# A change to a kernel

A Trainium2 kernel in raw Bass. Each change is traced through the code before it is run; then its result is given, and at the end why.

## The inputs

From the reference program:

~~~python
D_MODEL = 1024
BATCH = 1
SEQ = 256
DEPTH = 1
D_CONV = D_MODEL
CONV_W = 3
N_HEADS = 8
HEAD_DIM = 128
D_ATTN = N_HEADS * HEAD_DIM
MOBA_BLOCK = 256
MOBA_TOPK = 3
Q_CHUNK = 64
D_FF = 2816
EPS = 1e-6
D_IN = 3 * D_CONV + 3 * D_ATTN + 2 * D_MODEL
kernel_name = "hybrid_conv_moba_gated_block"
_drawn_inputs = setup_inputs
def setup_inputs(seed: int = 0) -> dict:
    key = jax.random.key(seed)
    ks = jax.random.split(key, 16)
    nrm = lambda k, shape, fan_in: jax.random.normal(k, shape, jnp.float32) * (fan_in ** -0.5)
    return {
        "x": jax.random.normal(ks[0], (BATCH, SEQ, D_MODEL), jnp.float32),
        "norm_mix": 1.0 + 0.02 * jax.random.normal(ks[1], (D_MODEL,), jnp.float32),
        "w_in": nrm(ks[2], (D_MODEL, D_IN), D_MODEL),
        "conv_a_w": nrm(ks[3], (CONV_W, D_CONV), CONV_W),
        "q_norm": 1.0 + 0.02 * jax.random.normal(ks[4], (HEAD_DIM,), jnp.float32),
        "k_norm": 1.0 + 0.02 * jax.random.normal(ks[5], (HEAD_DIM,), jnp.float32),
        "w_out_a": nrm(ks[6], (D_CONV, D_MODEL), D_CONV),
        "w_out_b": nrm(ks[7], (D_ATTN, D_MODEL), D_ATTN),
        "w_o": nrm(ks[8], (D_MODEL, D_MODEL), D_MODEL),
        "norm_ffn": 1.0 + 0.02 * jax.random.normal(ks[9], (D_MODEL,), jnp.float32),
        "w_up": nrm(ks[10], (D_MODEL, 2 * D_FF), D_MODEL),
        "ffn_conv_w": nrm(ks[11], (CONV_W, 2 * D_FF), CONV_W),
        "ffn_conv_b": 0.02 * jax.random.normal(ks[12], (2 * D_FF,), jnp.float32),
        "w_down": nrm(ks[13], (D_FF, D_MODEL), D_FF),
    }
def setup_inputs(seed=0):
    import zlib
    import numpy as np
    out = dict(_drawn_inputs(seed))
    spreads = {}
    factors = {'norm_mix': 2.795,
     'q_norm': 8.0,
     'k_norm': 21.909,
     'norm_ffn': 12.246,
     'ffn_conv_b': 12.455}
    for name, (base, spread) in spreads.items():
        noise = np.random.default_rng([zlib.crc32(name.encode()), seed]).standard_normal(out[name].shape)
        drawn = base * np.exp(spread * noise) if base else spread * noise
        out[name] = __import__('jax').numpy.asarray(drawn.astype(out[name].dtype))
    for name, factor in factors.items():
        out[name] = (out[name] * factor).astype(out[name].dtype)
    return out
~~~

## The kernel

This version passes the check below. Parts that the changes do not touch are left out, as marked.

~~~python
from contextlib import ExitStack
import concourse.bass as bass
from concourse import mybir
F32 = mybir.dt.float32
F32R = mybir.dt.float32r
BF16 = mybir.dt.bfloat16
ALU = mybir.AluOpType
ACT = mybir.ActivationFunctionType
AX_X = mybir.AxisListType.X
P = 128
SEQ = 256
TT = SEQ // P
D = 1024
KT = D // P
HEADS = 8
DFF = 2816
FT = DFF // P
EPS = 1e-6
SCALE = float(P) ** -0.5
# ... lines 20 to 25 stand in the diff
PAIRS = FT // 2
PC_CONV_A = 0
PC_QN = PC_CONV_A + KT * 3
PC_KN = PC_QN + 1
PC_FW = PC_KN + 1
PC_FB = PC_FW + FT * 2 * 3
PC_NM = PC_FB + FT * 2
PC_ALL = PC_NM + KT
def build(nc, x, norm_ffn, params, stream, out):
    ctx = ExitStack()
    with ctx:
        def sb(name, shape, dt=F32):
            return ctx.enter_context(nc.sbuf_tensor(name, shape, dt))
        def sem(name):
            return ctx.enter_context(nc.semaphore(name))
        raw = sb("raw", [P, SLOTS, UNIT])
        w_hi = sb("w_hi", [P, SLOTS, UNIT], F32R)
        w_lo = sb("w_lo", [P, SLOTS, UNIT], F32R)
        acts = sb("acts", [P, 3, 2, KT, SEQ], F32R)
        x_tok = sb("x_tok", [P, TT, D])
        qkv = sb("qkv", [P, 3, TT, D])
        gates = sb("gates", [P, 2, KT, SEQ])
        prm = sb("prm", [P, PC_ALL])
        ident = sb("ident", [P, P])
# ... lines 50 to 53 left out
        r_row = sb("r_row", [P, SEQ])
        qkT = sb("qkT", [P, 2, 2, SEQ])
# ... lines 56 to 64 left out
        half = sb("half", [P, 2 * TT * HEADS])
        mx = sb("mx", [P, 2, 2])
# ... lines 67 to 73 left out
        xn_feat = qflat[:, 4096:6144].rearrange("p (k t) -> p k t", k=KT)
# ... lines 75 to 78 left out
        hg_tok = qflat[:, 0:2048].rearrange("p (t d) -> p t d", t=TT)
        g_ffn = qflat[:, 2048:3072]
        junk_h = gflat[:, 2048:4096].rearrange("p (t c d) -> p t c d", t=TT, c=2)
        y_up = gflat[:, 0:1024].rearrange("p (u g t) -> p u g t", u=2, g=2)
        silu_g = gflat[:, 1024:1536].rearrange("p (u t) -> p u t", u=2)
        up_sc = qflat[:, 3072:4096].rearrange("p (u g t) -> p u g t", u=2, g=2)
        s_pair = gflat[:, 1536:2048].rearrange("p (u t) -> p u t", u=2)
        out_tok = qflat[:, 4096:6144].rearrange("p (t d) -> p t d", t=TT)
        banks = [ctx.enter_context(nc.psum_tensor(f"bank{i}", [P, 512], F32)) for i in range(8)]
        zb = banks[0:4]
        qkT_ps, score_ps, probsT_ps, o_ps = banks[4:8]
# ... lines 90 to 100 stand in the diff
        zeroed, ident_ready, half_ready = sem("zeroed"), sem("ident_ready"), sem("half_ready")
        x_turned, xT_hi, xT_ready = sem("x_turned"), sem("xT_hi"), sem("xT_ready")
        x_squared, x_rms_step, x_rms = sem("x_squared"), sem("x_rms_step"), sem("x_rms")
        xn_ready, xn_hi, xn_split = sem("xn_ready"), sem("xn_hi"), sem("xn_split")
        diag_ready, r_broadcast, r_row_ready = sem("diag_ready"), sem("r_broadcast"), sem("r_row_ready")
        h_added, h_squared, h_rms_step, h_rms = sem("h_added"), sem("h_squared"), sem("h_rms_step"), sem("h_rms")
        hg_ready, h_turned, hT_hi, hT_ready = sem("hg_ready"), sem("h_turned"), sem("hT_hi"), sem("hT_ready")
        qkv_copied, qk_squared, ssq_ready = sem("qkv_copied"), sem("qk_squared"), sem("ssq_ready")
        qk_rms_step, qk_rms = sem("qk_rms_step"), sem("qk_rms")
        qk_normed, qk_turned, qkT_ready = sem("qk_normed"), sem("qk_turned"), sem("qkT_ready")
        scores_ready, max_found, negmax_ready = sem("scores_ready"), sem("max_found"), sem("negmax_ready")
        exp_done, sums_inverted, probs_ready = sem("exp_done"), sem("sums_inverted"), sem("probs_ready")
        probs_turned, probsT_ready, o_ready = sem("probs_turned"), sem("probsT_ready"), sem("o_ready")
        o_hi, branch_split = sem("o_hi"), sem("branch_split")
        gate_copied, feat_taken = sem("gate_copied"), sem("feat_taken")
        gates_ready, conv_step = sem("gates_ready"), sem("conv_step")
        a_hi, m_sum, m_hi, m_ready = sem("a_hi"), sem("m_sum"), sem("m_hi"), sem("m_ready")
        wo_ready = sem("wo_ready")
        up_scaled, up_tap2, up_tap1, up_conv = sem("up_scaled"), sem("up_tap2"), sem("up_tap1"), sem("up_conv")
        silu_ready, s_product, s_hi, s_ready = sem("silu_ready"), sem("s_product"), sem("s_hi"), sem("s_ready")
# ... lines 121 to 139 stand in the diff
                    sp.dma_start(raw[:, s, :], unit_at(i * SLOTS + s)).then_inc(raw_landed[s], 16)
            sp.wait_ge(feat_taken, U_OUTB - U_C)
            sp.dma_start(g_ffn, norm_ffn.to_broadcast([P, D])).then_inc(gffn_landed, 16)
            def load_ffn(slot, unit, split_before):
                sp.wait_ge(lo_ready, split_before)
# ... lines 145 to 158 stand in the diff
            pool.memset(ident_bf[:], 0.0).then_inc(zeroed, 1)
            pool.memset(mask_bf[:], 0.0).then_inc(zeroed, 1)
            pool.memset(ones[:], 1.0)
            pool.memset(half[:], -0.5).then_inc(half_ready, 1)
            pool.wait_ge(zeroed, 3)
            for m in (ident, ident_bf):
# ... lines 165 to 168 left out
            pool.wait_ge(half_ready, 1)
            for t in range(TT):
                pool.wait_ge(x_squared, t + 1)
                pool.tensor_scalar(sst[:, t:t + 1], ssx[:, t:t + 1], 1.0 / D, EPS, ALU.mult, ALU.add).then_inc(x_rms_step, 1)
                pool.wait_ge(x_rms_step, t + 1)
                pool.tensor_tensor(rx[:, t:t + 1], sst[:, t:t + 1], half[:, 0:1], ALU.pow).then_inc(x_rms, 1)
            pool.wait_ge(ssq_ready, 4)
            pool.tensor_scalar(rqk[:], ssq[:], 1.0 / P, EPS, ALU.mult, ALU.add).then_inc(qk_rms_step, 1)
            pool.wait_ge(qk_rms_step, 1)
# ... lines 178 to 184 stand in the diff
                pool.wait_ge(h_rms_step, 2 * t + 2)
                pool.tensor_tensor(rh[:, t:t + 1], sst[:, t:t + 1], half[:, 0:1], ALU.pow).then_inc(h_rms, 1)
        @block.scalar
        def _(act):
            def split_hi(slot, landed, count, used=None):
                act.wait_ge(landed[slot], count)
                if used is not None:
                    act.wait_ge(weights_used, used)
                act.activation(w_hi[:, slot, :], raw[:, slot, :], ACT.Copy).then_inc(hi_ready, 1)
            def split_ahead(slot, i):
# ... lines 195 to 234 stand in the diff
                            if not squares:
                                done.then_inc(qkv_copied, 1)
                        if squares:
                            for t in range(TT):
                                act.activation(sq_tmp[:, t, :], zb[2 * c + t][:], ACT.Square,
                                               scale=rx[:, t:t + 1]).then_inc(qk_squared, 1)
# ... lines 241 to 258 stand in the diff
                act.wait_ge(negmax_ready, u + 1)
                if u >= 2:
                    act.wait_ge(probs_turned, u - 1)
                act.activation(probs[:, par, 0:2, :], score_ps[:, 0:SEQ].rearrange("p (a k) -> p a k", a=2), ACT.Exp,
                               bias=negmx[:, par, 0:1], scale=SCALE, accum_out=psums[:, par, 0:1])
                act.activation(probs[:, par, 2, :], score_ps[:, SEQ:SEQ + P], ACT.Exp,
                               bias=negmx[:, par, 1:2], scale=SCALE, accum_out=psums[:, par, 1:2]).then_inc(exp_done, 1)
                act.wait_ge(weights_used, n + 1)
                act.activation(gates[:, u // 4, 2 * (u % 4):2 * (u % 4) + 2, :], bank_pair(zb[n % 4]),
                               ACT.Copy).then_inc(gate_copied, 1)
            for n in range(U_C, U_B):
# ... lines 270 to 274 left out
            for u in range(4):
                n = U_B + u
                split_step(n - 1)
                act.wait_ge(feat_taken, n + 1 - U_C)
                act.activation(acts[:, 1, 0, 2 * u:2 * u + 2, :], a_feat[:, 2 * u:2 * u + 2, :], ACT.Copy).then_inc(a_hi, 1)
            for n in range(U_OUTB, U_OUTA):
                split_step(n - 1)
            split_step(U_OUTA - 1)
            for u in range(4):
# ... lines 284 to 322 stand in the diff
                if used is not None:
                    act.wait_ge(weights_used, used)
                act.activation(acts[:, region, 0, 0:2, :], s_pair, ACT.Copy).then_inc(s_hi, 1)
            split_hi(0, ffn_landed, 32, 45)
            tap2(0, 0)
            split_hi(1, ffn_landed, 32, 46)
# ... lines 329 to 356 stand in the diff
        def _(dve):
            def split_lo(slot, count):
# ... lines 359 to 379 stand in the diff
                    ins = dve.tensor_scalar(diag[:, t, :], ident[:], r[:, t:t + 1], None, ALU.mult)
                ins.then_inc(diag_ready, 1)
            def take_r_row(which, count):
                dve.wait_ge(r_broadcast, count)
                dve.tensor_copy(r_row[:], r_ps[which][:, 0:SEQ]).then_inc(r_row_ready, 1)
# ... lines 385 to 409 stand in the diff
                        c = s // 2
                        dve.wait_ge(qk_squared, i * 4 + (2 * c + 2))
                        dve.tensor_reduce(ssq[:, :, bass.ds(i, 1), 4 * c:4 * c + 4].rearrange("p t s h -> p t (s h)"),
# ... lines 413 to 428 stand in the diff
                dve.wait_ge(probs_turned, h + 1)
                if h >= 2:
                    dve.wait_ge(o_ready, h - 1)
                dve.tensor_copy(probsT[:, par, :, :], probsT_ps[:, 0:3 * P].rearrange("p (a q) -> p a q", a=3)).then_inc(probsT_ready, 1)
            def attention_out(h):
                dve.wait_ge(o_ready, h + 1)
                dve.tensor_copy(acts[:, 0, 0, h, :], o_ps[:, 0:SEQ]).then_inc(o_hi, 1)
                dve.wait_ge(o_hi, h + 1)
                dve.tensor_tensor(acts[:, 0, 1, h, :], o_ps[:, 0:SEQ], acts[:, 0, 0, h, :].bitcast(F32),
                                  ALU.subtract).then_inc(branch_split, 1)
            for u in range(HEADS):
                par = u % 2
# ... lines 441 to 511 left out
            for u in range(4):
                n = U_OUTA + u
                two = slice(2 * u, 2 * u + 2)
                dve.wait_ge(weights_used, n + 1)
                dve.tensor_tensor(u_feat[:, two, :], bank_pair(zb[n % 4]), gates[:, 0, two, :], ALU.mult).then_inc(feat_taken, 1)
                dve.wait_ge(feat_taken, n + 1 - U_C)
                dve.tensor_tensor(br_feat[:, two, :], u_feat[:, two, :], br_feat[:, two, :], ALU.add).then_inc(m_sum, 1)
                if u < 3:
                    split_lo(n % SLOTS, n + 5)
                dve.wait_ge(m_hi, u + 1)
# ... lines 522 to 576 stand in the diff
                dve.tensor_tensor(acts[:, 0, 1, 0:2, :], s_pair, acts[:, 0, 0, 0:2, :].bitcast(F32),
                                  ALU.subtract).then_inc(s_ready, 1)
            scale_up(0, 0)
            split_lo(0, 49)
            taps(0, 0)
            scale_up(1, 0)
            split_lo(1, 50)
# ... lines 584 to 586 left out
            split_lo(2, 51)
            hidden(1, 2)
            hidden_lo(1)
            taps(0, 1)
# ... lines 591 to 612 stand in the diff
                hidden(u, j * 2 + u + 1)
                dve.wait_ge(s_hi, PAIRS + u)
                dve.tensor_tensor(acts[:, 2, 1, u, :], s_pair[:, u, :], acts[:, 2, 0, u, :].bitcast(F32),
                                  ALU.subtract).then_inc(s_ready, 1)
            for t in range(TT):
                for c in range(2):
                    part = slice(c * 512, (c + 1) * 512)
                    dve.wait_ge(down_ready, 2 * t + c + 1)
                    dve.tensor_tensor(out_tok[:, t, part], zb[2 * t + c][:], x_tok[:, t, part], ALU.add).then_inc(out_ready, 1)
        @block.tensor
        def _(pe):
            def three_pass(out_, st, mv, start, stop):
                pe.matmul(out_, st(0), mv(0), start=start, stop=False)
                pe.matmul(out_, st(0), mv(1), start=False, stop=False)
# ... lines 627 to 634 stand in the diff
                        lambda h: acts[:, region, h, k, :] if isinstance(region, int) else
                        acts[:, bass.ds(region, 1), h, k, :].rearrange("p a t -> p (a t)"),
                        k == 0, k == KT - 1)
                return last
            def token_product(slot, k, t, bank, region):
                return three_pass(bank[:], lambda h: acts[:, region, h, k, t * P:(t + 1) * P],
                                  lambda h: weights(h, slot)[:, (k % 4) * 512:(k % 4 + 1) * 512], k == 0, k == KT - 1)
            def broadcast(which, count):
                pe.wait_ge(diag_ready, count)
# ... lines 644 to 676 stand in the diff
                qkv_section(i, False)
            pe.wait_ge(xn_split, 1)
            def turn_qk(h):
                pe.wait_ge(qk_normed, h + 1)
                if h:
                    pe.wait_ge(qkT_ready, h)
                for s in range(2):
                    for t in range(TT):
                        last = pe.transpose(qkT_ps[:, s * SEQ + t * P:s * SEQ + (t + 1) * P],
                                            qkv[:, s, t, h * P:(h + 1) * P], ident[:])
# ... lines 687 to 729 left out
            def feature_section(i, first_unit, region):
                for s in range(SLOTS):
                    pe.wait_ge(lo_ready, i * SLOTS + (first_unit + s + 1))
                    pe.wait_ge(feat_taken, i * SLOTS + (first_unit + s + 1 - U_X))
                    feature_tile(s, 0, zb[s], region)
                    feature_tile(s, 1, zb[s], region).then_inc(weights_used, 1)
            with pe.Fori(0, 2) as i:
                feature_section(i, U_X, 2)
# ... lines 738 to 773 stand in the diff
                return three_pass(zb[2 * t + c][:], lambda h: acts[:, region, h, kk, t * P:(t + 1) * P],
                                  lambda h: weights(h, slot)[:, kk * D + c * 512:kk * D + (c + 1) * 512], start, stop)
            def down(split, pairs, start=False):
                pe.wait_ge(lo_ready, split)
                pe.wait_ge(s_ready, pairs)
                for t in range(TT):
                    for c in range(2):
# ... lines 781 to 799 stand in the diff
                    for c in range(2):
                        last = down_part(3, kk, t, c, 2, False, kk == 1)
                        if kk:
                            last.then_inc(down_ready, 1)
def weight_stream(w_in, w_out_a, w_out_b, w_o, w_up, w_down):
    import numpy as np
    def token(w):
        return w.reshape(2, 4, P, 2, 512).transpose(3, 0, 2, 1, 4).reshape(4, P, UNIT)
    def feature(w):
        return w.reshape(KT, P, 4, 256).transpose(2, 1, 0, 3).reshape(4, P, UNIT)
    b, c, x, q, k, v, ga, gb = (w_in[:, i * D:(i + 1) * D] for i in range(8))
    up = w_up.reshape(KT, P, 2, FT, P).transpose(3, 1, 0, 2, 4).reshape(FT, P, UNIT)
    down = w_down.reshape(PAIRS, 2, P, D).transpose(0, 2, 1, 3).reshape(PAIRS, P, UNIT)
# ... lines 813 to 842 left out
~~~

## The check

Each version is built for the chip and then run in the instruction-level simulator with its race detector on. The run must end, and the outputs must be finite and agree with the reference within bounds. A version can fail by a data race, a semaphore race, a deadlock, NaN or inf, wrong values, a read of memory that it has not written, or a refusal by the build. The simulator fills memory that was never written with NaN and refuses most reads of bytes that still belong to an earlier tile.

## Change 1, to the kernel above

~~~diff
--- before.py
+++ after.py
@@ -20,6 +20,7 @@
 MASKED = -3.0e38
 UNIT = 2048
 SLOTS = 4
+QUARTERS = 12
 SEC_V, SEC_GA, SEC_C, SEC_X, SEC_OUTB, SEC_WO = 2, 3, 5, 6, 8, 10
 U_GA, U_C, U_X, U_B, U_OUTB, U_OUTA, U_WO = 12, 20, 24, 28, 32, 36, 40
 U_FFN = 44
@@ -90,11 +91,11 @@
         tb = banks[4:8]
         r_ps = {"x": banks[3], "h": banks[7]}
         upb = banks[4:6]
-        x_landed = [sem(f"x_landed{t}") for t in range(TT)]
+        x_landed = [[sem(f"x_landed{t}_{c}") for c in range(2)] for t in range(TT)]
         gffn_landed, prm_landed = sem("gffn_landed"), sem("prm_landed")
-        first_landed = [sem(f"first_landed{c}") for c in range(3)]
-        first_hi, first_lo = sem("first_hi"), sem("first_lo")
         raw_landed = [sem(f"raw_landed{s}") for s in range(SLOTS)]
+        quarter_landed = [raw_landed[q // 4] if q % 4 == 3 else sem(f"quarter_landed{q}") for q in range(QUARTERS)]
+        quarter_hi, quarter_lo = sem("quarter_hi"), sem("quarter_lo")
         ffn_landed = [sem(f"ffn_landed{s}") for s in range(SLOTS)]
         out_stored = sem("out_stored")
         hi_ready, lo_ready, weights_used = sem("hi_ready"), sem("lo_ready"), sem("weights_used")
@@ -121,19 +122,29 @@
         down_ready, out_ready = sem("down_ready"), sem("out_ready")
         def bank_pair(b):
             return b[:].rearrange("p (a t) -> p a t", a=2)
+        def quarter(q):
+            return slice(q % 4 * UNIT // 4, (q % 4 + 1) * UNIT // 4)
+        def quarter_count(q):
+            return q - q // 4 + 1
         block = ctx.enter_context(nc.Block())
         @block.sync
         def _(sp):
             def unit_at(n):
                 return stream[bass.ds(n, 1), :, :].rearrange("a p n -> (a p) n")
             sp.dma_start(prm[:], params).then_inc(prm_landed, 16)
-            for t in range(TT):
-                sp.dma_start(x_tok[:, t, :], x[t * P:(t + 1) * P, :]).then_inc(x_landed[t], 16)
-            for c in range(4):
-                part = slice(c * 512, (c + 1) * 512)
-                sp.dma_start(raw[:, 0, part], stream[0, :, part]).then_inc((first_landed + [raw_landed[0]])[c], 16)
-            for s in range(1, SLOTS):
-                sp.dma_start(raw[:, s, :], stream[s, :, :]).then_inc(raw_landed[s], 16)
+            def load_x(c):
+                cols = slice(c * D // 2, (c + 1) * D // 2)
+                for t in range(TT):
+                    sp.dma_start(x_tok[:, t, cols], x[t * P:(t + 1) * P, cols]).then_inc(x_landed[t][c], 16)
+            def load_quarter(q):
+                sp.dma_start(raw[:, q // 4, quarter(q)], stream[q // 4, :, quarter(q)]).then_inc(quarter_landed[q], 16)
+            load_x(0)
+            load_quarter(0)
+            load_quarter(1)
+            load_x(1)
+            for q in range(2, QUARTERS):
+                load_quarter(q)
+            sp.dma_start(raw[:, 3, :], stream[3, :, :]).then_inc(raw_landed[3], 16)
             with sp.Fori(1, U_FFN // SLOTS) as i:
                 for s in range(SLOTS):
                     sp.wait_ge(lo_ready, i * SLOTS + (s + 1 - SLOTS))
@@ -145,14 +156,16 @@
                 sp.dma_start(raw[:, slot, :], unit).then_inc(ffn_landed[slot], 16)
             for slot, pos, before in ((0, 44, 41), (1, 45, 42), (2, 46, 43), (3, 47, 44), (0, 48, 45)):
                 load_ffn(slot, stream[pos, :, :], before)
+            load_ffn(3, stream[U_FFN + 3 * PAIRS - 1, :, :], 48)
             with sp.Fori(2, PAIRS) as j:
                 for n, slot in enumerate((1, 2, 0)):
-                    load_ffn(slot, unit_at(j * 3 + (U_FFN - 1 + n)), j * 3 + (U_FFN - 3 + n))
-            load_ffn(3, stream[U_FFN + 3 * PAIRS - 1, :, :], 48)
+                    load_ffn(slot, unit_at(j * 3 + (U_FFN - 1 + n)), j * 3 + (U_FFN - 2 + n))
             for t in range(TT):
-                sp.wait_ge(out_ready, 2 * (t + 1))
-                sp.dma_start(out[t * P:(t + 1) * P, :], out_tok[:, t, :]).then_inc(out_stored, 16)
-            sp.wait_ge(out_stored, 16 * TT)
+                for c in range(2):
+                    part = slice(c * 512, (c + 1) * 512)
+                    sp.wait_ge(out_ready, 2 * t + c + 1)
+                    sp.dma_start(out[t * P:(t + 1) * P, part], out_tok[:, t, part]).then_inc(out_stored, 16)
+            sp.wait_ge(out_stored, 16 * 2 * TT)
         @block.gpsimd
         def _(pool):
             pool.memset(ident[:], 0.0).then_inc(zeroed, 1)
@@ -178,7 +191,7 @@
             pool.tensor_tensor(rqk[:].rearrange("p t s h -> p (t s h)"), rqk[:].rearrange("p t s h -> p (t s h)"),
                                half[:], ALU.pow).then_inc(qk_rms, 1)
             for t in range(TT):
-                pool.wait_ge(h_squared, 2 * (t + 1))
+                pool.wait_ge(h_squared, TT + t + 1)
                 pool.tensor_tensor(rh[:, t:t + 1], ssh[:, t, 0:1], ssh[:, t, 1:2], ALU.add).then_inc(h_rms_step, 1)
                 pool.wait_ge(h_rms_step, 2 * t + 1)
                 pool.tensor_scalar(sst[:, t:t + 1], rh[:, t:t + 1], 1.0 / D, EPS, ALU.mult, ALU.add).then_inc(h_rms_step, 1)
@@ -195,40 +208,42 @@
                 split_hi(slot, raw_landed, i * 16 + 16, i * SLOTS + (slot + 1 - SLOTS))
             def split_step(n):
                 split_ahead(n % SLOTS, n // SLOTS + 1)
-            def xT_hi_part(b):
+            def quarter_hi_part(q):
+                act.wait_ge(quarter_landed[q], 16)
+                act.activation(w_hi[:, q // 4, quarter(q)], raw[:, q // 4, quarter(q)],
+                               ACT.Copy).then_inc(hi_ready if q % 4 == 3 else quarter_hi, 1)
+            act.wait_ge(half_ready, 1)
+            act.activation(mx[:, 0, :], half[:, 0:2], ACT.Copy)
+            act.wait_ge(prm_landed, 16)
+            for b in range(4):
                 act.wait_ge(x_turned, b + 1)
                 for k in (2 * b, 2 * b + 1):
                     ins = act.activation(acts[:, 1, 0, k, :], tb[b][:, (k % 2) * SEQ:(k % 2 + 1) * SEQ], ACT.Copy,
                                          scale=prm[:, PC_NM + k:PC_NM + k + 1])
                 ins.then_inc(xT_hi, 1)
-            def first_hi_part(c):
-                part = slice(c * 512, (c + 1) * 512)
-                act.wait_ge((first_landed + [raw_landed[0]])[c], 16)
-                act.activation(w_hi[:, 0, part], raw[:, 0, part], ACT.Copy).then_inc(first_hi if c < 3 else hi_ready, 1)
-            act.wait_ge(prm_landed, 16)
-            xT_hi_part(0)
-            first_hi_part(0)
-            first_hi_part(1)
-            xT_hi_part(1)
-            first_hi_part(2)
-            first_hi_part(3)
-            xT_hi_part(2)
-            xT_hi_part(3)
-            split_hi(1, raw_landed, 16)
+                quarter_hi_part(2 * b)
+                quarter_hi_part(2 * b + 1)
             for t in range(TT):
-                act.wait_ge(x_landed[t], 16)
+                for c in range(2):
+                    act.wait_ge(x_landed[t][c], 16)
                 if t:
                     act.wait_ge(x_squared, t)
                 act.activation(junk_x, x_tok[:, t, :], ACT.Square, accum_out=ssx[:, t:t + 1]).then_inc(x_squared, 1)
-            split_hi(2, raw_landed, 16)
+            for q in range(KT, QUARTERS):
+                quarter_hi_part(q)
             split_hi(3, raw_landed, 16)
-            act.wait_ge(xn_ready, 1)
-            act.activation(acts[:, 2, 0, :, :], xn_feat, ACT.Copy).then_inc(xn_hi, 1)
             def qkv_section(i, squares):
                 for s in range(SLOTS):
+                    if not squares and s == 0:
+                        act.wait_ge(xn_ready, 1)
+                        act.activation(acts[:, 2, 0, :, :], xn_feat, ACT.Copy).then_inc(xn_hi, 1)
+                    if not squares and s == 3:
+                        take_qkT(0)
                     if s % 2:
                         c = s // 2
                         act.wait_ge(weights_used, i * SLOTS + (s + 1))
+                        if not squares and c == 0:
+                            act.wait_ge(xn_split, 1)
                         for t in range(TT):
                             done = act.activation(qkv[:, bass.ds(i, 1), t, c * 512:(c + 1) * 512].rearrange("p a d -> p (a d)"),
                                                   zb[2 * c + t][:], ACT.Copy, scale=rx[:, t:t + 1])
@@ -241,18 +256,21 @@
                     split_ahead(s, i + 1)
                     if s % 2 and squares:
                         act.wait_ge(ssq_ready, i * 2 + (c + 1))
+            def take_qkT(u):
+                act.wait_ge(qk_turned, u + 1)
+                if u >= 2:
+                    act.wait_ge(scores_ready, u - 1)
+                act.activation(qkT[:, u % 2, 0, :], qkT_ps[:, 0:SEQ], ACT.Copy, scale=prm[:, PC_QN:PC_QN + 1])
+                act.activation(qkT[:, u % 2, 1, :], qkT_ps[:, SEQ:2 * SEQ], ACT.Copy,
+                               scale=prm[:, PC_KN:PC_KN + 1]).then_inc(qkT_ready, 1)
             act.wait_ge(x_rms, TT)
             with act.Fori(0, SEC_V) as i:
                 qkv_section(i, True)
             qkv_section(SEC_V, False)
             for u in range(HEADS):
                 par = u % 2
-                act.wait_ge(qk_turned, u + 1)
-                if u >= 2:
-                    act.wait_ge(scores_ready, u - 1)
-                act.activation(qkT[:, par, 0, :], qkT_ps[:, 0:SEQ], ACT.Copy, scale=prm[:, PC_QN:PC_QN + 1])
-                act.activation(qkT[:, par, 1, :], qkT_ps[:, SEQ:2 * SEQ], ACT.Copy,
-                               scale=prm[:, PC_KN:PC_KN + 1]).then_inc(qkT_ready, 1)
+                if u:
+                    take_qkT(u)
                 n = U_GA + u
                 if u:
                     split_step(n - 1)
@@ -284,39 +302,39 @@
                 split_step(U_OUTA + u)
                 act.wait_ge(m_sum, u + 1)
                 act.activation(acts[:, 2, 0, 2 * u:2 * u + 2, :], br_feat[:, 2 * u:2 * u + 2, :], ACT.Copy).then_inc(m_hi, 1)
-            def h_squares(t, c):
-                act.wait_ge(h_added, 2 * t + c + 1)
+            def h_squares(b):
+                c, t = divmod(b, 2)
+                act.wait_ge(h_added, b + 1)
                 act.activation(junk_h[:, t, c, :], x_tok[:, t, c * 512:(c + 1) * 512], ACT.Square,
                                accum_out=ssh[:, t, c:c + 1]).then_inc(h_squared, 1)
             def hT_hi_part(b):
+                c, t = divmod(b, 2)
                 act.wait_ge(h_turned, b + 1)
-                t, k4 = b // 2, 4 * (b % 2)
-                act.activation(acts[:, 1, 0, k4:k4 + 4, t * P:(t + 1) * P], tb[b][:].rearrange("p (k t) -> p k t", k=4),
+                act.activation(acts[:, 1, 0, 4 * c:4 * c + 4, t * P:(t + 1) * P], tb[b][:].rearrange("p (k t) -> p k t", k=4),
                                ACT.Copy).then_inc(hT_hi, 1)
-            h_squares(0, 0)
-            h_squares(0, 1)
+            h_squares(0)
+            h_squares(1)
             hT_hi_part(0)
-            split_hi(0, ffn_landed, 16, 41)
+            split_hi(0, ffn_landed, 16, 42)
+            split_hi(1, ffn_landed, 16, 42)
+            h_squares(2)
             hT_hi_part(1)
-            h_squares(1, 0)
-            split_hi(1, ffn_landed, 16, 42)
             hT_hi_part(2)
             hT_hi_part(3)
-            h_squares(1, 1)
-            split_hi(2, ffn_landed, 16, 43)
+            h_squares(3)
+            split_hi(2, ffn_landed, 16, 44)
             split_hi(3, ffn_landed, 16, 44)
             def tap2(u, j):
-                act.wait_ge(up_scaled, j * 2 + (u + 1))
-                if not (isinstance(j, int) and j == 0):
-                    act.wait_ge(s_product, j * 2 + (u - 1))
                 for g in range(2):
+                    act.wait_ge(up_scaled, j * 4 + (2 * u + g + 1))
+                    if g == 0 and not (isinstance(j, int) and j == 0):
+                        act.wait_ge(s_product, j * 2 + (u - 1))
                     col = j * 4 + (2 * u + g)
-                    ins = act.activation(y_up[:, u, g, :], up_sc[:, u, g, :], ACT.Identity,
-                                         scale=prm[:, bass.ds(col * 3 + (PC_FW + 2), 1)],
-                                         bias=prm[:, bass.ds(col + PC_FB, 1)])
-                ins.then_inc(up_tap2, 1)
-            def silu(u, done):
-                act.wait_ge(up_conv, done)
+                    act.activation(y_up[:, u, g, :], up_sc[:, u, g, :], ACT.Identity,
+                                   scale=prm[:, bass.ds(col * 3 + (PC_FW + 2), 1)],
+                                   bias=prm[:, bass.ds(col + PC_FB, 1)]).then_inc(up_tap2, 1)
+            def silu(u, halves):
+                act.wait_ge(up_conv, halves)
                 act.activation(silu_g[:, u, :], y_up[:, u, 0, :], ACT.Silu).then_inc(silu_ready, 1)
             def hidden_hi(tiles, used, region=0):
                 act.wait_ge(s_product, tiles)
@@ -329,28 +347,28 @@
             silu(0, 1)
             tap2(1, 0)
             split_hi(2, ffn_landed, 32, 47)
-            silu(1, 2)
+            silu(1, 3)
             hidden_hi(2, None)
             tap2(0, 1)
-            silu(0, 3)
+            silu(0, 5)
             tap2(1, 1)
+            split_hi(3, ffn_landed, 32, 48)
             with act.Fori(2, PAIRS - 1) as j:
                 split_hi(0, ffn_landed, j * 16 + 16, j * 3 + (U_FFN - 1))
-                silu(1, j * 2)
+                silu(1, j * 4 - 1)
                 hidden_hi(j * 2, j * 3 + (U_FFN - 1))
                 split_hi(1, ffn_landed, j * 16 + 16, j * 3 + U_FFN)
                 tap2(0, j)
                 split_hi(2, ffn_landed, j * 16 + 16, j * 3 + (U_FFN + 1))
-                silu(0, j * 2 + 1)
+                silu(0, j * 4 + 1)
                 tap2(1, j)
             j = PAIRS - 1
             split_hi(0, ffn_landed, j * 16 + 16, j * 3 + (U_FFN - 1))
-            silu(1, j * 2)
+            silu(1, j * 4 - 1)
             hidden_hi(j * 2, j * 3 + (U_FFN - 1))
-            split_hi(3, ffn_landed, 32)
             for u in range(2):
                 tap2(u, j)
-                silu(u, j * 2 + u + 1)
+                silu(u, j * 4 + 2 * u + 1)
                 act.wait_ge(s_product, j * 2 + u + 1)
                 act.activation(acts[:, 2, 0, u, :], s_pair[:, u, :], ACT.Copy).then_inc(s_hi, 1)
         @block.vector
@@ -359,21 +377,14 @@
                 dve.wait_ge(hi_ready, count)
                 dve.tensor_tensor(w_lo[:, slot, :], raw[:, slot, :], w_hi[:, slot, :].bitcast(F32),
                                   ALU.subtract).then_inc(lo_ready, 1)
-            def xT_lo_part(b):
-                dve.wait_ge(xT_hi, b + 1)
-                for k in (2 * b, 2 * b + 1):
-                    ins = dve.scalar_tensor_tensor(out=acts[:, 1, 1, k, :], in0=tb[b][:, (k % 2) * SEQ:(k % 2 + 1) * SEQ],
-                                                   scalar=prm[:, PC_NM + k:PC_NM + k + 1],
-                                                   in1=acts[:, 1, 0, k, :].bitcast(F32), op0=ALU.mult, op1=ALU.subtract)
-                ins.then_inc(xT_ready, 1)
-            def first_lo_part(c):
-                part = slice(c * 512, (c + 1) * 512)
-                if c < 3:
-                    dve.wait_ge(first_hi, c + 1)
+            def quarter_lo_part(q):
+                if q % 4 == 3:
+                    dve.wait_ge(hi_ready, q // 4 + 1)
                 else:
-                    dve.wait_ge(hi_ready, 1)
-                dve.tensor_tensor(w_lo[:, 0, part], raw[:, 0, part], w_hi[:, 0, part].bitcast(F32),
-                                  ALU.subtract).then_inc(first_lo if c < 3 else lo_ready, 1)
+                    dve.wait_ge(quarter_hi, quarter_count(q))
+                dve.tensor_tensor(w_lo[:, q // 4, quarter(q)], raw[:, q // 4, quarter(q)],
+                                  w_hi[:, q // 4, quarter(q)].bitcast(F32), ALU.subtract).then_inc(
+                                      lo_ready if q % 4 == 3 else quarter_lo, 1)
             def broadcast_rms(r, rms):
                 dve.wait_ge(rms, TT)
                 for t in range(TT):
@@ -385,25 +396,24 @@
                 dve.wait_ge(r_row_ready, count)
             dve.wait_ge(prm_landed, 16)
             dve.wait_ge(ident_ready, 3)
-            xT_lo_part(0)
-            first_lo_part(0)
-            first_lo_part(1)
-            xT_lo_part(1)
-            first_lo_part(2)
-            first_lo_part(3)
-            xT_lo_part(2)
-            xT_lo_part(3)
-            split_lo(1, 2)
+            for b in range(4):
+                dve.wait_ge(xT_hi, b + 1)
+                for k in (2 * b, 2 * b + 1):
+                    dve.scalar_tensor_tensor(out=acts[:, 1, 1, k, :], in0=tb[b][:, (k % 2) * SEQ:(k % 2 + 1) * SEQ],
+                                             scalar=prm[:, PC_NM + k:PC_NM + k + 1], in1=acts[:, 1, 0, k, :].bitcast(F32),
+                                             op0=ALU.mult, op1=ALU.subtract).then_inc(xT_ready, 1)
+                    if k % 2 == 0:
+                        quarter_lo_part(k)
+                quarter_lo_part(2 * b + 1)
             broadcast_rms(rx, x_rms)
-            split_lo(2, 3)
+            for q in range(KT, QUARTERS):
+                quarter_lo_part(q)
             take_r_row("x", 1)
+            split_lo(3, 4)
             for k in range(KT):
                 ins = dve.scalar_tensor_tensor(out=xn_feat[:, k, :], in0=tb[k // 2][:, (k % 2) * SEQ:(k % 2 + 1) * SEQ],
                                                scalar=prm[:, PC_NM + k:PC_NM + k + 1], in1=r_row[:], op0=ALU.mult, op1=ALU.mult)
             ins.then_inc(xn_ready, 1)
-            split_lo(3, 4)
-            dve.wait_ge(xn_hi, 1)
-            dve.tensor_tensor(acts[:, 2, 1, :, :], xn_feat, acts[:, 2, 0, :, :].bitcast(F32), ALU.subtract).then_inc(xn_split, 1)
             def qkv_section(i, squares):
                 for s in range(SLOTS):
                     if squares and s % 2:
@@ -413,16 +423,20 @@
                                           sq_tmp[:].rearrange("p t (h d) -> p t h d", h=4),
                                           axis=AX_X, op=ALU.add).then_inc(ssq_ready, 1)
                     if not squares and s == 0:
+                        dve.wait_ge(xn_hi, 1)
+                        dve.tensor_tensor(acts[:, 2, 1, :, :], xn_feat, acts[:, 2, 0, :, :].bitcast(F32),
+                                          ALU.subtract).then_inc(xn_split, 1)
+                    if not squares and s == 1:
                         norm_qk(0)
                     split_lo(s, i * SLOTS + (s + 5))
             def norm_qk(h):
+                dve.wait_ge(qk_rms, 1)
                 for t in range(TT):
                     view = qkv[:, 0:2, t, h * P:(h + 1) * P]
                     ins = dve.tensor_tensor(view, view, rqk[:, t, :, h:h + 1].to_broadcast([P, 2, P]), ALU.mult)
                 ins.then_inc(qk_normed, 1)
             with dve.Fori(0, SEC_V) as i:
                 qkv_section(i, True)
-            dve.wait_ge(qk_rms, 1)
             qkv_section(SEC_V, False)
             def attention_tail(h):
                 par = h % 2
@@ -522,55 +536,55 @@
                 dve.tensor_tensor(acts[:, 2, 1, two, :], br_feat[:, two, :], acts[:, 2, 0, two, :].bitcast(F32),
                                   ALU.subtract).then_inc(m_ready, 1)
             split_lo(3, U_WO + 4)
-            def add_h(t, c):
+            def add_h(b):
+                c, t = divmod(b, 2)
                 if t == 0:
                     dve.wait_ge(wo_ready, c + 1)
                 else:
                     dve.wait_ge(weights_used, U_WO + 2 * (c + 1))
                 part = x_tok[:, t, c * 512:(c + 1) * 512]
-                dve.tensor_tensor(part, zb[2 * t + c][:], part, ALU.add).then_inc(h_added, 1)
-                dve.wait_ge(h_added, 2 * t + c + 1)
+                dve.tensor_tensor(part, zb[b][:], part, ALU.add).then_inc(h_added, 1)
+                dve.wait_ge(h_added, b + 1)
                 dve.tensor_tensor(hg_tok[:, t, c * 512:(c + 1) * 512], part, g_ffn[:, c * 512:(c + 1) * 512],
                                   ALU.mult).then_inc(hg_ready, 1)
             def hT_lo_part(b):
+                c, t = divmod(b, 2)
                 dve.wait_ge(hT_hi, b + 1)
-                t, k4 = b // 2, 4 * (b % 2)
-                dve.tensor_tensor(acts[:, 1, 1, k4:k4 + 4, t * P:(t + 1) * P], tb[b][:].rearrange("p (k t) -> p k t", k=4),
-                                  acts[:, 1, 0, k4:k4 + 4, t * P:(t + 1) * P].bitcast(F32), ALU.subtract).then_inc(hT_ready, 1)
+                dve.tensor_tensor(acts[:, 1, 1, 4 * c:4 * c + 4, t * P:(t + 1) * P], tb[b][:].rearrange("p (k t) -> p k t", k=4),
+                                  acts[:, 1, 0, 4 * c:4 * c + 4, t * P:(t + 1) * P].bitcast(F32), ALU.subtract).then_inc(hT_ready, 1)
             dve.wait_ge(gffn_landed, 16)
-            add_h(0, 0)
-            add_h(0, 1)
+            add_h(0)
+            add_h(1)
             hT_lo_part(0)
-            add_h(1, 0)
             split_lo(0, U_FFN + 1)
+            add_h(2)
+            split_lo(1, U_FFN + 2)
             hT_lo_part(1)
-            add_h(1, 1)
             hT_lo_part(2)
+            add_h(3)
             hT_lo_part(3)
-            split_lo(1, U_FFN + 2)
             broadcast_rms(rh, h_rms)
             split_lo(2, U_FFN + 3)
+            take_r_row("h", 2)
             split_lo(3, U_FFN + 4)
-            take_r_row("h", 2)
             def scale_up(u, j):
                 first = isinstance(j, int) and j == 0
                 dve.wait_ge(weights_used, U_FFN + 1 + u if first else j * 3 + (U_FFN + u))
-                dve.tensor_tensor(up_sc[:, u, :, :], bank_pair(upb[u]), r_row[:].unsqueeze(1).to_broadcast([P, 2, SEQ]),
-                                  ALU.mult).then_inc(up_scaled, 1)
+                for g in range(2):
+                    dve.tensor_tensor(up_sc[:, u, g, :], upb[u][:, g * SEQ:(g + 1) * SEQ], r_row[:],
+                                      ALU.mult).then_inc(up_scaled, 1)
             def taps(u, j):
-                dve.wait_ge(up_tap2, j * 2 + (u + 1))
-                for tap, signal in ((1, up_tap1), (0, up_conv)):
+                for tap, before, signal in ((1, up_tap2, up_tap1), (0, up_tap1, up_conv)):
                     shift = 2 - tap
                     for g in range(2):
+                        dve.wait_ge(before, j * 4 + (2 * u + g + 1))
                         y = y_up[:, u, g, shift:SEQ]
                         w = prm[:, bass.ds((j * 4 + (2 * u + g)) * 3 + (PC_FW + tap), 1)]
-                        ins = dve.scalar_tensor_tensor(out=y, in0=up_sc[:, u, g, 0:SEQ - shift], scalar=w, in1=y,
-                                                       op0=ALU.mult, op1=ALU.add)
-                    ins.then_inc(signal, 1)
-                    if tap:
-                        dve.wait_ge(up_tap1, j * 2 + (u + 1))
+                        dve.scalar_tensor_tensor(out=y, in0=up_sc[:, u, g, 0:SEQ - shift], scalar=w, in1=y,
+                                                 op0=ALU.mult, op1=ALU.add).then_inc(signal, 1)
             def hidden(u, done):
                 dve.wait_ge(silu_ready, done)
+                dve.wait_ge(up_conv, done * 2)
                 dve.tensor_tensor(s_pair[:, u, :], silu_g[:, u, :], y_up[:, u, 1, :], ALU.mult).then_inc(s_product, 1)
             def hidden_lo(pairs):
                 dve.wait_ge(s_hi, pairs)
@@ -591,22 +605,22 @@
             scale_up(1, 1)
             hidden(0, 3)
             taps(1, 1)
+            split_lo(3, 52)
             with dve.Fori(2, PAIRS - 1) as j:
-                split_lo(0, j * 3 + (U_FFN + 2))
+                split_lo(0, j * 3 + (U_FFN + 3))
                 hidden(1, j * 2)
                 hidden_lo(j)
                 scale_up(0, j)
-                split_lo(1, j * 3 + (U_FFN + 3))
+                split_lo(1, j * 3 + (U_FFN + 4))
                 taps(0, j)
                 scale_up(1, j)
-                split_lo(2, j * 3 + (U_FFN + 4))
+                split_lo(2, j * 3 + (U_FFN + 5))
                 hidden(0, j * 2 + 1)
                 taps(1, j)
             j = PAIRS - 1
-            split_lo(0, j * 3 + (U_FFN + 2))
+            split_lo(0, j * 3 + (U_FFN + 3))
             hidden(1, j * 2)
             hidden_lo(j)
-            split_lo(3, j * 3 + (U_FFN + 3))
             for u in range(2):
                 scale_up(u, j)
                 taps(u, j)
@@ -627,8 +641,8 @@
                 return pe.matmul(out_, st(1), mv(0), start=False, stop=stop)
             def weights(part, slot):
                 return (w_hi, w_lo)[part][:, slot, :]
-            def feature_tile(slot, a, bank, region):
-                for k in range(KT):
+            def feature_tile(slot, a, bank, region, half=None):
+                for k in range(KT) if half is None else range(4 * half, 4 * half + 4):
                     last = three_pass(
                         bank[:, a * SEQ:(a + 1) * SEQ],
                         lambda h: weights(h, slot)[:, k * 256 + a * P:k * 256 + (a + 1) * P],
@@ -644,33 +658,41 @@
                 for t in range(TT):
                     ins = pe.matmul(r_ps[which][:, t * P:(t + 1) * P], ones[:], diag[:, t, :], start=True, stop=True)
                 ins.then_inc(r_broadcast, 1)
+            def turn_x(c):
+                for t in range(TT):
+                    pe.wait_ge(x_landed[t][c], 16)
+                    for k in range(4 * c, 4 * c + 4):
+                        ins = pe.transpose(tb[k // 2][:, (k % 2) * SEQ + t * P:(k % 2) * SEQ + (t + 1) * P],
+                                           x_tok[:, t, k * P:(k + 1) * P], ident[:])
+                        if t == TT - 1 and k % 2:
+                            ins.then_inc(x_turned, 1)
             pe.wait_ge(ident_ready, 3)
-            for t in range(TT):
-                pe.wait_ge(x_landed[t], 16)
-                for k in range(KT):
-                    ins = pe.transpose(tb[k // 2][:, (k % 2) * SEQ + t * P:(k % 2) * SEQ + (t + 1) * P],
-                                       x_tok[:, t, k * P:(k + 1) * P], ident[:])
-                    if t == TT - 1 and k % 2:
-                        ins.then_inc(x_turned, 1)
+            turn_x(0)
             def qkv_section(i, first):
                 for c in range(2):
                     if not first:
                         pe.wait_ge(qk_squared, i * 4 + (2 * c - 2))
-                    elif c:
-                        pe.wait_ge(r_row_ready, 1)
                     for kh in range(2):
                         slot = 2 * c + kh
-                        if not first or slot:
+                        if not first or slot == 3:
                             pe.wait_ge(lo_ready, i * SLOTS + (slot + 1))
                         for k in range(4 * kh, 4 * kh + 4):
-                            if first and slot == 0:
-                                pe.wait_ge(first_lo if k < 3 else lo_ready, k + 1 if k < 3 else 1)
-                            if first and c == 0 and k % 2 == 0:
-                                pe.wait_ge(xT_ready, k // 2 + 1)
+                            q = 4 * slot + k % 4
+                            if first and q < QUARTERS:
+                                if q % 4 == 3:
+                                    pe.wait_ge(lo_ready, slot + 1)
+                                else:
+                                    pe.wait_ge(quarter_lo, quarter_count(q))
+                            if first and c == 0:
+                                pe.wait_ge(xT_ready, k + 1)
                             for t in range(TT):
+                                if first and c and k == 0 and t == TT - 1:
+                                    pe.wait_ge(r_row_ready, 1)
                                 last = token_product(slot, k, t, zb[2 * c + t], 1)
+                            if first and q == 0:
+                                turn_x(1)
                         last.then_inc(weights_used, 1)
-                        if first and slot == 0:
+                        if first and slot == 1:
                             broadcast("x", 1)
             qkv_section(0, True)
             with pe.Fori(1, SEC_V + 1) as i:
@@ -738,36 +760,44 @@
             with pe.Fori(0, 2) as i:
                 pe.wait_ge(branch_split, i * 4 + HEADS)
                 feature_section(i, U_OUTB, i)
-            def turn_h(t, c):
-                b = 2 * t + c
+            def turn_h(b):
+                c, t = divmod(b, 2)
                 pe.wait_ge(hg_ready, b + 1)
                 for k in range(4):
                     ins = pe.transpose(tb[b][:, k * P:(k + 1) * P], hg_tok[:, t, (4 * c + k) * P:(4 * c + k + 1) * P], ident[:])
                 ins.then_inc(h_turned, 1)
-            for t in range(TT):
-                for c in range(2):
-                    if t == 0:
-                        pe.wait_ge(feat_taken, U_OUTA - U_C + c + 1)
-                    for k in range(KT):
-                        if t == 0 and k % 4 == 0:
-                            pe.wait_ge(lo_ready, U_WO + 2 * c + k // 4 + 1)
-                        if t == 0 and c == 0 and k % 2 == 0:
-                            pe.wait_ge(m_ready, k // 2 + 1)
-                        last = token_product(2 * c + k // 4, k, t, zb[2 * t + c], 2)
-                    if t == 0:
-                        last.then_inc(wo_ready, 1)
-                    else:
-                        last.then_inc(weights_used, 2)
-                    if (t, c) == (0, 1):
-                        turn_h(0, 0)
-                    elif (t, c) == (1, 0):
-                        turn_h(0, 1)
-            turn_h(1, 0)
-            turn_h(1, 1)
+            def wo_half(b, kh):
+                c, t = divmod(b, 2)
+                if t == 0:
+                    pe.wait_ge(lo_ready, U_WO + 2 * c + kh + 1)
+                for k in range(4 * kh, 4 * kh + 4):
+                    if b == 0 and k % 2 == 0:
+                        pe.wait_ge(m_ready, k // 2 + 1)
+                    last = token_product(2 * c + kh, k, t, zb[b], 2)
+                if kh:
+                    last.then_inc(wo_ready, 1) if t == 0 else last.then_inc(weights_used, 2)
+            for b in range(2 * TT):
+                wo_half(b, 0)
+                if b == 3:
+                    turn_h(2)
+                wo_half(b, 1)
+                if b in (1, 2):
+                    turn_h(b - 1)
+            for u in range(2):
+                pe.wait_ge(hT_ready, 2)
+                pe.wait_ge(lo_ready, U_FFN + 1 + u)
+                feature_tile(u, 0, upb[u], 1, half=0)
+                if u == 0:
+                    turn_h(3)
+            pe.wait_ge(hT_ready, 4)
+            for u in range(2):
+                feature_tile(u, 0, upb[u], 1, half=1)
+                feature_tile(u, 1, upb[u], 1).then_inc(weights_used, 1)
+                if u == 0:
+                    broadcast("h", 2)
             def up(u, slot, split, scaled):
                 pe.wait_ge(lo_ready, split)
-                if scaled is not None:
-                    pe.wait_ge(up_scaled, scaled)
+                pe.wait_ge(up_scaled, scaled)
                 feature_tile(slot, 0, upb[u], 1)
                 feature_tile(slot, 1, upb[u], 1).then_inc(weights_used, 1)
             def down_part(slot, kk, t, c, region, start, stop):
@@ -781,19 +811,14 @@
                         for kk in range(2):
                             last = down_part(0, kk, t, c, 0, start and kk == 0, False)
                 last.then_inc(weights_used, 1)
-            pe.wait_ge(hT_ready, 4)
-            up(0, 0, 45, None)
-            broadcast("h", 2)
-            up(1, 1, 46, None)
-            up(0, 2, 47, 1)
-            up(1, 3, 48, 2)
+            up(0, 2, 47, 2)
+            up(1, 3, 48, 4)
             pe.wait_ge(h_added, 4)
             down(49, 1, start=True)
             with pe.Fori(2, PAIRS) as j:
-                up(0, 1, j * 3 + U_FFN, j * 2 - 1)
-                up(1, 2, j * 3 + (U_FFN + 1), j * 2)
-                down(j * 3 + (U_FFN + 2), j)
-            pe.wait_ge(lo_ready, U_FFN + 3 * PAIRS)
+                up(0, 1, j * 3 + (U_FFN + 1), j * 4 - 2)
+                up(1, 2, j * 3 + (U_FFN + 2), j * 4)
+                down(j * 3 + (U_FFN + 3), j)
             for kk in range(2):
                 pe.wait_ge(s_ready, PAIRS + kk)
                 for t in range(TT):
~~~

### Trace

1. The diff in order.
   - Constants: QUARTERS = 12.
   - Semaphores: x_landed becomes 2x2; quarter_landed aliases raw_landed[0..2] at q = 3, 7, 11; quarter_hi and quarter_lo are new.
   - sync: x in column halves, slots 0 to 2 in quarters, slot 3 whole; ffn slot 3 loaded before the loop with bound 48; loop bounds raised by one; the output stored in four parts.
   - gpsimd: the h_squared wait becomes TT + t + 1.
   - scalar: a dummy activation into mx, quarter splits, xn_hi and take_qkT(0) moved into the V section, h order by b, tap2 per half g, silu counts, the split of slot 3 moved.
   - vector: quarter_lo, per-k xT_ready, xn_split and norm_qk moved, add_h/hT by b, scale_up and taps per half, slot 3 split moved.
   - tensor: turn_x, waits per quarter, wo_half, split up tiles, new counts.

2. Loads. q = 3, 7, 11 signal raw_landed[0..2] with 16, the others their own semaphore. Slot 0 is split into w_hi only quarter by quarter: act waits quarter_landed[3] >= 16 for the last, and each earlier quarter has its own wait. The refill at i = 1 waits `lo_ready, i * SLOTS + (s + 1 - SLOTS)` = 1 for slot 0. lo_ready's first increment comes from quarter 3's lo, on DVE after the lo of quarters 0 to 2. DVE is FIFO, yet does quarter 2's completion precede quarter 3's? The Trainium skill's VectorE page says the next op does not start until the pipe empties, and the PSUM page calls its queue strict FIFO; the previous code used the same first_lo then lo_ready form. The count closes.

3. quarter_count(q) = q - q//4 + 1: q = 0,1,2 give 1,2,3; q = 4 gives 4; q = 8 gives 7, q = 10 gives 9. quarter_hi has nine increments on one engine in that order, so each wait is met only by the intended prefix. hi_ready: 1, 2, 3 from q = 3, 7, 11, then slot 3 gives 4; DVE's split_lo(3, 4) agrees.

4. Opening order. PE: turn_x(0) fills k 0..3 in banks tb[0], tb[1]. x_turned increments at t = 1, k = 1 and 3: values 1, 2. ACT b = 0 waits 1, then quarters 0 and 1; b = 1 waits 2, then quarters 2, 3; b = 2 waits 3, which needs turn_x(1). PE reaches turn_x(1) after q = 0's product: quarter_lo >= 1, xT_ready >= 1. DVE b = 0: xT k=0, lo 0, xT k=1, lo 1. No cycle. But turn_x(1) writes tb[2], tb[3] = banks 6, 7, while DVE reads bank 4 or 5: distinct. At b = 0, ACT reads bank 4 after x_turned 1; PE is writing bank 5 then. x_turned 1 follows every transpose of bank 4 (t=0 all k, t=1 k=0,1). DVE and ACT on bank 4 are ordered by xT_hi. Closed for banks.

5. ACT's dummy: `act.activation(mx[:, 0, :], half[:, 0:2], ACT.Copy)` after half_ready. mx is later written by DVE (max) for par 0. Is the write-after-write ordered? ACT then proceeds through increments such as xT_hi that DVE waits on; the increments of later in-order ACT instructions cover it. half is [P, 32], mx [P,2,2]: shapes 2 and 2.

6. Bank use in section 0. `r_ps["x"]` is banks[3], also zb[3], where t = 1, c = 1 accumulates. broadcast("x") now comes after slot 1, before slot 2; zb[3] is first written at k = 0, t = 1 of c = 1, and there PE waits r_row_ready >= 1. take_r_row's copy of bank 3 gives it. broadcast waits diag_ready 1, from DVE broadcast_rms after x_rms TT, which needs ACT x_squared after quarters 0..7: no PE slot 2 dependency. DVE then does quarters 8 to 11 before take_r_row. PE at c = 1 waits quarter_lo for q = 8 before t = 0; ACT supplies quarters 8 to 11 without PE. Fine. q at c = 1, kh = 0: slot 2, k 0..3 gives 8..11; slot 3 q = 12+ is skipped and lo_ready >= 4 is awaited. Slot 1, k = 4..7: q = 4..7. Right.

7. xn_feat reads tb[0..3] on DVE before norm. The qkT/score/probs banks 4..7 are next written by turn_qk(0) after xn_split, unchanged. split_lo(3,4) precedes the xn loop. ACT waits xn_ready in the V section s = 0: DVE gave xn_ready before its loop. DVE section V s = 0 waits xn_hi, which ACT gives at V s = 0. ACT before that ran sections 0, 1, whose ssq waits DVE satisfies.
   xn_feat is qflat[:, 4096:6144], the V region of qkv (3*2*1024 = 6144). ACT copies V into it at s = 1, and now waits xn_split >= 1 first. Does anything in Fori write it? i = 0, 1 write Q, K: 0..4095. Closed. junk_x and sq_tmp lie in unprinted lines; unchanged there except order: sq_tmp in section 0 is written while xn_split is now pending. If sq_tmp overlays acts region 2 or xn_feat the move would matter, but its definition is not printed.

8. take_qkT(0) in V section at s = 3, before the V copy of c = 1. It needs qk_turned 1: PE turn_qk(0) after V section on PE and xn_split. PE's V section waits, for c = 1, qk_squared 8 + 0 = 8+2*1-2 = 8 and lo_ready 12. lo_ready 12 belongs to DVE's section i = 1; i = 2 slot 3 is lo of `i*4+(s+5)`, pre-split for the next section. So PE finishes V without V-section splits, V's c = 1 using slots already split. qk_normed: DVE at V s = 1 does norm_qk(0), then split_lo(1). DVE at V s = 0 does split_lo(0, 13), needing ACT's split at s = 0 (`split_ahead(s, i+1)` weights_used 9): fine. ACT's s = 3 waits qk_turned with splits s = 0..2 issued; PE turn_qk waits only qk_normed. If a PE instruction before turn_qk waited lo_ready 16, a cycle would arise; 12 is the printed need. norm_qk waits qk_rms, needing ssq_ready 4. No cycle. take_qkT for u = 1 onward is as before.

9. Phase WO. b = 2c + t, and zb[2c+t] = zb[b]. PE order: b = 0 halves, b = 1 with turn_h(0) after it, b = 2 then turn_h(1), b = 3 with turn_h(2) between halves. wo_ready: t = 0 at b = 0, 2 gives 1, 2; weights_used += 2 at b = 1, 3: 42, 44. DVE add_h(0) waits wo_ready 1, add_h(1) weights_used 42, add_h(2) wo_ready 2, add_h(3) 44. zb[0..3] previously held output A sums: the former code waited feat_taken `U_OUTA - U_C + c + 1` before each bank at t = 0, and t = 1 bank 2t + c. The removed block listed: c = 0 value 17, c = 1 value 18. The new wo_half has none. Is it covered? m_ready k//2+1 at b = 0: k = 0 waits 1, which DVE issues at u = 0 after feat_taken n = 36 (17). At kh = 1 m_ready 4 covers all four feat_taken reads, as DVE does bank u before m_ready u+1. So bank 0 is written after m_ready 1, and banks 1..3 after m_ready 4. Closed.

10. Weights slots. ACT split_hi(0, ffn, 16, 42) and slot 1 at 42: both slots 0, 1 are used by b = 0, 1; 42 follows b = 1. Slots 2, 3 wait 44. The raw refills wait lo_ready 41..44. ACT order: h_squares 0, 1, hT_hi(0), splits 0, 1, h_squares(2), hT_hi 1, 2, 3, h_squares(3). hT_hi(3) waits h_turned 4 = turn_h(3), which PE issues after feature_tile(0, half=0), waiting hT_ready 2 and lo_ready 45. DVE order: add 0, 1, lo_part 0, split_lo(0,45), add 2, split_lo(1), lo_part 1, lo_part 2, add 3, lo_part 3. turn_h(3) needs hg_ready 4, add_h(3): weights_used 44 from wo b = 3. hT_ready 2 from lo_part(1), needing turn_h(1) after b = 2. turn_h(2) needs add_h(2), reached after split_lo(0). No cycle.

11. Bank check: upb = banks 4, 5 = tb[0], tb[1]. The half-0 tile writes banks 4 and 5 after hT_ready 2, i.e. both DVE reads of tb[0], tb[1]. Region 1 k 0..3 both t are from b = 0, 1: ready. Half 1 waits hT_ready 4. For tb[3] and r_ps["h"] = bank 7: broadcast after hT_ready 4. In u order, feature_tile(0,0,half 1) then `feature_tile(u, 1, upb[u], 1)` start at k = 0 in the same bank, columns 256..511. Its first_mm clears the bank's bits after group a = 0 ended. But between halves of u = 0, is another start in bank 4? turn_h(3) writes bank 7; u = 1 half 0 writes bank 5. Clean. Acts region 1 was formerly a_feat hi/lo; OUTA has ended.

12. h_squared: ACT emits b = 0 (t0), 1 (t1), 2 (t0), 3 (t1). Pool t = 0 waits 3, t = 1 waits 4. Right. rh waits h_rms_step 2t+1 unchanged. broadcast_rms at DVE waits h_rms after lo_part(3); ACT h_squares(3) follows hT_hi(3). Fine. junk_h [0,1024·2] on gflat 2048..4095 unchanged.

13. FFN counts. up_scaled: per (j,u,g) 4j+2u+g+1. PE up(0,2) waits 2, up(1,3) waits 4; loop j = 2: 4j-2 = 6 is pair 1 u0, 8 is u1. up_conv: 4j+2u+2 total; silu waits gate half: tap-0 g = 0, count 4j+2u+1: (0,0) 1, (1,0) 3, (0,1) 5, loop silu(1, 4j-1) = 7 at j = 2 for j = 1: 4+2+1 = 7. hidden waits up_conv done*2, g = 1 done. tap2's y_up reuse waits s_product; g = 1 follows on the same queue. up_sc overwrites: scale_up(u,j) follows the previous pair's taps on DVE, with hidden's up_conv wait between them. Does taps' tap1 g=0 wait before each? `up_tap2` count 4j+2u+g+1, tap0 on up_tap1. Right. hT_lo writes nothing there. up_sc lies in qflat 3072..4095; hg_tok 0..2047: disjoint.

14. Slot 3. lo_ready: 45..48, 49 (slot 0), 50, 51, then 52 for slot 3; loop j = 2 gives 0: hi 2*3+47 = 53, 54, 55. PE loop j = 2: up slots 1, 2 at lo 50 and 51, by `j*3+(U_FFN+1)` = 51 and 52, down at 53. Slot 1 was 50, slot 2 51; PE waits 51, 52, over-waiting by one at j = 2. For j = 3: slot 1 lo is 54, wait 54. Right, so j = 2 waits slot 3's split. DVE reaches split_lo(3,52) after taps(1,1), needing hidden(0,3) and scale_up(1,1), which need pair 1's up.

15. Which PE step makes pair 1? up(0,2), up(1,3) before down(49): pair 1's weights are? Stream units 44, 45 (pair 0 up), 46, 47 (pair 1 up), 48 down 0. scale_up(0,1) waits weights_used 3+44 = 47, satisfied by up(0,2). So pair 1 needs no loop. ACT's split_hi(3, 32, 48) waits weights_used 48 (up(1,3)). sp's load of slot 3 waits lo_ready 48, and precedes the loop loads, whose bounds are j = 2: 51-? `j*3+42` = 48, 49, 50.

16. Loop load j = 2: slot 1 waits 48 where slot 1's last lo is 46; slot 2 waits 49 (47 needed); slot 0 waits 50 (49 needed). j = 3: slot 1 waits 51, but its previous lo: slot 1 in j = 2 is the split_lo(1, 50) before the loop; needs 50. Slot 2: 52, needs 51. Slot 0: 53, and needs 53. No cycle: 52 needs slot 3 landed, issued earlier.
    ACT loop used counts: weights_used at slot 0 j = 2: j*3+43 = 49 (down pair 0), unaffected. PE's final down(3) waits s_ready only; lo 52 is implied by loop waits >= 53. w_lo slot 3 was read by up(1,3): DVE's split follows hi 52, which waited 48.

17. Final stores: out_ready 2t+c+1, four DMAs, 64 awaited. Forecast: a pass. The riskiest new access is zb[1..3] overwritten in wo_half without feat_taken; the m_ready wait at k = 6 of b = 0 orders it. Remaining doubt lies in left-out sq_tmp and junk_x views.

Verdict before the run: it passes the check (chance of passing: 77 in 100).

### Result

The version passed the check.

## Why change 1 passed

A near version failed with a data race:

~~~text
PsumBankConflict: PSUM bank conflict (core 0): Activation READ(bank4) and the earlier PE WRITE(bank4) both use PSUM bank 4, partitions 0-31, and nothing orders them: the earlier instruction is PE instruction #6 and engine Activation is only synchronized with PE instructions through #5.
Prior Instruction I-1485 :  PE Matmult out=[dt.float32@bank4_set+384:[[512, 128], [1, 128]]] in=[dt.float32@ident_set:[[128, 128], [1, 128]], dt.float32@x_tok_set+1152:[[2048, 128], [1, 128]]] start_tensor_calc=True stop_tensor_calc=True is_transpose=True tile_size=(128, 128) tile_position=(0, 0)  update:S[x_turned]++1
[cut]
~~~

From that version to this one:

~~~diff
--- before.py
+++ after.py
@@ -216,9 +216,12 @@
             act.activation(mx[:, 0, :], half[:, 0:2], ACT.Copy)
             act.wait_ge(prm_landed, 16)
-            for k in range(KT):
-                act.wait_ge(x_turned, k + 1)
-                act.activation(acts[:, 1, 0, k, :], tb[k // 2][:, (k % 2) * SEQ:(k % 2 + 1) * SEQ], ACT.Copy,
-                               scale=prm[:, PC_NM + k:PC_NM + k + 1]).then_inc(xT_hi, 1)
-                quarter_hi_part(k)
+            for b in range(4):
+                act.wait_ge(x_turned, b + 1)
+                for k in (2 * b, 2 * b + 1):
+                    ins = act.activation(acts[:, 1, 0, k, :], tb[b][:, (k % 2) * SEQ:(k % 2 + 1) * SEQ], ACT.Copy,
+                                         scale=prm[:, PC_NM + k:PC_NM + k + 1])
+                ins.then_inc(xT_hi, 1)
+                quarter_hi_part(2 * b)
+                quarter_hi_part(2 * b + 1)
             for t in range(TT):
                 for c in range(2):
@@ -394,10 +397,13 @@
             dve.wait_ge(prm_landed, 16)
             dve.wait_ge(ident_ready, 3)
-            for k in range(KT):
-                dve.wait_ge(xT_hi, k + 1)
-                dve.scalar_tensor_tensor(out=acts[:, 1, 1, k, :], in0=tb[k // 2][:, (k % 2) * SEQ:(k % 2 + 1) * SEQ],
-                                         scalar=prm[:, PC_NM + k:PC_NM + k + 1], in1=acts[:, 1, 0, k, :].bitcast(F32),
-                                         op0=ALU.mult, op1=ALU.subtract).then_inc(xT_ready, 1)
-                quarter_lo_part(k)
+            for b in range(4):
+                dve.wait_ge(xT_hi, b + 1)
+                for k in (2 * b, 2 * b + 1):
+                    dve.scalar_tensor_tensor(out=acts[:, 1, 1, k, :], in0=tb[b][:, (k % 2) * SEQ:(k % 2 + 1) * SEQ],
+                                             scalar=prm[:, PC_NM + k:PC_NM + k + 1], in1=acts[:, 1, 0, k, :].bitcast(F32),
+                                             op0=ALU.mult, op1=ALU.subtract).then_inc(xT_ready, 1)
+                    if k % 2 == 0:
+                        quarter_lo_part(k)
+                quarter_lo_part(2 * b + 1)
             broadcast_rms(rx, x_rms)
             for q in range(KT, QUARTERS):
@@ -659,5 +665,5 @@
                         ins = pe.transpose(tb[k // 2][:, (k % 2) * SEQ + t * P:(k % 2) * SEQ + (t + 1) * P],
                                            x_tok[:, t, k * P:(k + 1) * P], ident[:])
-                        if t == TT - 1:
+                        if t == TT - 1 and k % 2:
                             ins.then_inc(x_turned, 1)
             pe.wait_ge(ident_ready, 3)
~~~

The easiest place to break is the opening, where bank 4 (`tb[0]`) holds the transposes of both k = 0 and k = 1. `turn_x(0)` issues k = 0..3 for t = 0, then k = 0 and k = 1 for t = 1. `if t == TT - 1 and k % 2` raises `x_turned` only after the odd k, the last write to the bank, and ACT's `act.wait_ge(x_turned, b + 1)` precedes both reads of `tb[b]`.

The near version raised `x_turned` for every k at t = 1, and ACT read k = 0 after the first increment. The message names the pair: Activation's READ of bank 4, synchronized through PE #5, against PE #6 writing bank4 +384 from x_tok +1152. That is k = 1, t = 1: 256 + 128 and 1024 + 128. The columns differ, but the bank is the same. The rule comes from the message and from the Trainium skill's PSUM page: two engines on one bank and quadrant must be ordered, whatever the columns.

The DVE hunk guards a sibling pair. `dve.wait_ge(xT_hi, b + 1)` now waits until both ACT reads of the bank are done; per-k counts would let DVE read k = 0 while ACT reads k = 1. That pair was not run to a message. `turn_x(1)` writes banks 6 and 7, apart from the reads of banks 4 and 5.

On a chip. No chip run of this version is shown, and a pass in the simulator leaves that open.

The trace in hindsight. Step 4 decided it: "x_turned 1 follows every transpose of bank 4" and "ordered by xT_hi" are the two facts the near version lacked, though step 17 ranked `zb[1..3]` in `wo_half` as riskier; that order does hold through `m_ready` 4. Step 2 leans on the pipe flush for quarter order, while the same page says an op that is not held starts earlier. Steps 5, 7 and 8 rest on left-out lines (the DVE maximum, `sq_tmp`, PE after `turn_qk`). The pass settles those doubts for the simulator only.

To carry over. When a PSUM bank filled by several transposes is handed over in finer pieces, check that the signal follows the last write to the whole bank, not just to the columns read, and that a second reading engine waits for the first reader's last access to that bank.
